# A change to a kernel

A Trainium2 kernel in raw Bass. Each change is traced through the code before it is run; then its result is given, and at the end why.

## The inputs

From the reference program:

~~~python
D_MODEL = 1024
BATCH = 1
SEQ = 1024
DEPTH = 1
CTX_LEN = 256
GRID_W = 64
D_MIX = D_MODEL
GLA_WIDTH = D_MIX // 2
CONV_WIDTH = D_MIX // 4
POOL_WIDTH = D_MIX - GLA_WIDTH - CONV_WIDTH
GLA_HEADS = 4
GLA_DV = GLA_WIDTH // GLA_HEADS
GLA_DK = GLA_DV // 2
GLA_KEY_WIDTH = GLA_HEADS * GLA_DK
GATE_RANK = 16
GATE_TAU = 16.0
CHUNK = 64
CONV_K = 3
CONV_HEADS = 4
POOL_WINDOWS = (2, 4, 8, 16)
POOL_GROUP = POOL_WIDTH // len(POOL_WINDOWS)
D_FF = 4 * D_MODEL
N_MOD = 6
EPS = 1e-6
Q_OFF = 0
K_OFF = Q_OFF + GLA_KEY_WIDTH
V_OFF = K_OFF + GLA_KEY_WIDTH
G_OFF = V_OFF + GLA_WIDTH
R_OFF = G_OFF + 2 * GATE_RANK
CB_OFF = R_OFF + GLA_WIDTH
CC_OFF = CB_OFF + CONV_WIDTH
CH_OFF = CC_OFF + CONV_WIDTH
P_OFF = CH_OFF + CONV_WIDTH
IN_COLS = P_OFF + POOL_WIDTH
kernel_name = 'hybrid_gla_conv_pool_dit_trunk'
_drawn_inputs = setup_inputs
def setup_inputs(seed: int = 0) -> dict:
    key = jax.random.key(seed)
    ks = jax.random.split(key, 20)
    f32 = jnp.float32
    nrm = lambda k, shape, s: jax.random.normal(k, shape, f32) * s
    return {
        'x': nrm(ks[0], (BATCH, SEQ, D_MODEL), 1.0),
        'c': nrm(ks[1], (BATCH, D_MODEL), 1.0),
        'ctx': nrm(ks[2], (BATCH, CTX_LEN, D_MODEL), 1.0),
        'c_ctx': nrm(ks[3], (D_MODEL,), 1.0),
        'w_mod': nrm(ks[4], (DEPTH, D_MODEL, N_MOD * D_MODEL), 0.5 * D_MODEL ** -0.5),
        'b_mod': nrm(ks[5], (DEPTH, N_MOD * D_MODEL), 0.02),
        'norm1_w': 1.0 + nrm(ks[6], (DEPTH, D_MODEL), 0.02),
        'norm2_w': 1.0 + nrm(ks[7], (DEPTH, D_MODEL), 0.02),
        'w_in': nrm(ks[8], (DEPTH, D_MODEL, IN_COLS), D_MODEL ** -0.5),
        'gla_gate_w': nrm(ks[9], (DEPTH, 2, GATE_RANK, GLA_KEY_WIDTH), GATE_RANK ** -0.5),
        'gla_gate_b': jax.random.uniform(ks[10], (DEPTH, 2, GLA_KEY_WIDTH), f32, 1.0, 5.0),
        'gla_norm_w': 1.0 + nrm(ks[11], (DEPTH, GLA_DV), 0.02),
        'conv_w': nrm(ks[12], (DEPTH, CONV_K, CONV_WIDTH), CONV_K ** -0.5),
        'pool_w': nrm(ks[13], (DEPTH, len(POOL_WINDOWS), POOL_GROUP, POOL_GROUP), POOL_GROUP ** -0.5),
        'pool_scale': 1.0 + nrm(ks[14], (DEPTH, POOL_WIDTH), 0.02),
        'w_out': nrm(ks[15], (DEPTH, D_MIX, D_MODEL), D_MIX ** -0.5),
        'w_mlp1': nrm(ks[16], (DEPTH, D_MODEL, D_FF), D_MODEL ** -0.5),
        'w_mlp2': nrm(ks[17], (DEPTH, D_FF, D_MODEL), D_FF ** -0.5),
        'final_norm_w': 1.0 + nrm(ks[18], (D_MODEL,), 0.02),
    }
def setup_inputs(seed=0):
    import zlib
    import numpy as np
    out = dict(_drawn_inputs(seed))
    spreads = {}
    factors = {'norm1_w': 6.302,
     'norm2_w': 41.263,
     'gla_gate_w': 2.749,
     'gla_norm_w': 64.0,
     'pool_scale': 64.0,
     'final_norm_w': 8.427,
     'ctx': 5.58,
     'c_ctx': 8.0,
     'gla_gate_b': 3.481}
    for name, (base, spread) in spreads.items():
        noise = np.random.default_rng([zlib.crc32(name.encode()), seed]).standard_normal(out[name].shape)
        drawn = base * np.exp(spread * noise) if base else spread * noise
        out[name] = __import__('jax').numpy.asarray(drawn.astype(out[name].dtype))
    for name, factor in factors.items():
        out[name] = (out[name] * factor).astype(out[name].dtype)
    return out
~~~

## The kernel

This version passes the check below. Parts that the changes do not touch are left out, as marked.

~~~python
from contextlib import ExitStack
import concourse.bass as bass
from concourse import mybir
F32 = mybir.dt.float32
F32R = mybir.dt.float32r
U8 = mybir.dt.uint8
U32 = mybir.dt.uint32
ALU = mybir.AluOpType
ACT = mybir.ActivationFunctionType
P = 128
D = 1024
KT = D // P
# ... lines 13 to 16 left out
HEADS, DK, DV = 4, 64, 128
CH = 64
NCH = N // CH
# ... lines 20 to 23 left out
WINDOWS = (2, 4, 8, 16)
# ... lines 25 to 29 left out
KIB = 1024
# ... lines 31 to 34 left out
M_OF = {name: m for m, name in enumerate(MAIN)}
# ... lines 36 to 53 left out
def put_all(first, step, *jobs):
    for n, job in enumerate(jobs):
        put((first + step * n) // KT, (first + step * n) % KT, *job)
for _h in range(HEADS):
    for _i, _s in enumerate((2, 5, 7)):
# ... lines 59 to 65 left out
CHAIN_AT = (7 * 8 + 1, 9 * 8 - 2, 11 * 8 + 7, 12 * 8 + 7)
for _h in range(HEADS):
    put_all(CHAIN_AT[_h], 2, ("ch", _h, 0), ("ch", _h, 1), ("ch", _h, 2))
    put_all(CHAIN_AT[_h] + 5, 1, ("mx", _h, 0), ("mx", _h, 1))
# ... lines 70 to 83 left out
for _g, _q in enumerate((27, 53, 73, 93)):
# ... lines 85 to 97 left out
SMALL = [(_name, _j) for _j in range(KT // 2) for _name in ("rows", "turn")]
# ... lines 99 to 101 left out
S_OF = {job: s for s, job in enumerate(SMALL)}
# ... lines 103 to 111 left out
def hybrid_trunk(nc, wstream, wg_in, wm1, wm2, xt, ct, small_in, gw_in, out):
    ctx = ExitStack()
    with ctx:
        cursor = [(nc.sbuf_base + 63) // 64 * 64]
        def at(name, shape, dt, offset):
            return nc.alloc_sbuf_tensor_at(name, shape, dt, offset=offset)
# ... lines 118 to 129 left out
        wmod = [at(f"wmod{j}", [P, KT, HALF], F32, HA + place * KIB) for j, place in enumerate((0, 32, 16, 48))]
# ... lines 131 to 134 left out
        def col(name, rows=P):
            a, b = COLS[name]
            return small[0:rows, a:b]
        def one_col(name, i, rows=slice(0, P)):
            return small[rows, COLS[name][0] + i:COLS[name][0] + i + 1]
# ... lines 140 to 143 left out
        decay = at("decay", [P, HEADS, NCH], F32, area(4 * NCH * 4))
        STATE = area(4 * P * 4)
        state = at("state", [P, HEADS, DV], F32, STATE)
# ... lines 147 to 151 left out
        gw = at("gw", [P, HEADS, P], F32, EARLY)
        gw_parts = at("gw_parts", [P, HEADS, P], F32R, EARLY)
# ... lines 154 to 157 left out
        vct1 = at("vct1", [P, HEADS * DV], F32, VCT1)
        a_sum = at("a_sum", [P, 4, P], F32, VCT1)
        ZB = area(16 * KIB)
        ZC = area(16 * KIB)
        ZA = area(16 * KIB)
        ZD = area(8 * KIB)
        ZE = area(16 * KIB)
        ZT = area(16 * KIB)
        ZF = cursor[0]
        assert nc.sbuf_usable_end - ZF >= 18 * KIB, nc.sbuf_usable_end - ZF
        xs = at("xs", [P, KT, NA], F32, ZB)
        sq1 = at("sq1", [P, 2, NA], F32, ZA + 8 * KIB)
        acc1 = at("acc1", [P, NA], F32, ZA + 28 * KIB)
        rs1 = at("rs1", [P, NA], F32, ZF)
        mrow = at("mrow", [ROWS, 2, HALF], F32, ZF + 5 * KIB)
        silu_wide = at("silu_wide", [P, KT, 32], F32, ZE + 9 * KIB)
        fold = at("fold", [P, 2], F32, ZE + 10 * KIB)
        acc1b = at("acc1b", [P, NA], F32, ZA + 18 * KIB)
        c_hi = at("c_hi", [P, KT, NC], F32R, ZT)
        c_lo = at("c_lo", [P, KT, NC], F32R, ZT + 8 * KIB)
        qe = at("qe", [P, HEADS, N], F32, ZB)
        vtok = at("vtok", [P, TT, HEADS * DV], F32, ZC)
        ku = at("ku", [P, HEADS, N], F32, ZA)
        t1 = at("t1", [P, NA], F32, ZD)
        ktok = at("ktok", [P, 2, TT, P], F32, ZD)
        vtmp = at("vtmp", [P, NA], F32, ZE)
        mbuf = at("mbuf", [P, 2, N], F32, ZE + 8 * KIB)
        vct0 = at("vct0", [P, HEADS * DV], F32, ZE + 5 * KIB)
        ypool = at("ypool", [P, 2, N], F32, ZE)
        yconv = at("yconv", [P, 2, N], F32, ZE + 8 * KIB)
        tst = at("tst", [P, 2, NCH, DV], F32, ZT)
        zsb = at("zsb", [P, NA], F32R, ZF)
# ... lines 190 to 195 stand in the diff
        cpad = at("cpad", [P, NSEG, PADW], F32, ZF + 13 * KIB)
        zpad = at("zpad", [P, NSEG, SEG + 2], F32, ZF)
        rsig = at("rsig", [P, N], F32, ZF + 5 * KIB)
        sqo = at("sqo", [P, N], F32, ZF + 10 * KIB)
        rso = at("rso", [P, N], F32, ZF + 14 * KIB)
        early_hi = at("early_hi", [P, 2, N], F32R, ZA)
        early_lo = at("early_lo", [P, 2, N], F32R, ZA + 8 * KIB)
        X = at("X", [P, KT, N], F32, ZB)
        h_hi = at("h_hi", [P, KT, N], F32R, ZA)
        h_lo = at("h_lo", [P, KT, N], F32R, ZA + 32 * KIB)
        ZG = ZA + 64 * KIB
        assert nc.sbuf_usable_end - ZG >= 10 * KIB
        sq2 = at("sq2", [P, N], F32, ZG)
        acc2 = at("acc2", [P, N], F32, ZG + 4 * KIB)
        rs2 = at("rs2", [P, N], F32, ZG)
        xg = at("xg", [P, KT, N], F32, ZA + 32 * KIB)
        hid = at("hid", [P, 2, N], F32, ZG)
        part_sum = at("part_sum", [P, 2, 2, P], F32, ZG + 8 * KIB)
        sqx = at("sqx", [P, KT, N], F32, ZA)
        LATE = (SMALL_AT + NFIRST * 4 + 31) // 32 * 32
        raw1 = at("raw1", [P, KT, P], F32, LATE)
        t_tmp = at("t_tmp", [P, 2, HALF], F32, LATE + 8 * KIB)
        assert LATE + 12 * KIB <= ZB, (LATE, ZB)
        W_AT = [w_hi_at, w_lo_at, w_hi_at + 4 * KIB, w_lo_at + 4 * KIB, HA + 56 * KIB, HA + 60 * KIB, LATE + 4 * KIB]
        slots = [at(f"slot{n}", [P, 2, 2, 2, P], F32R, W_AT[n]) for n in range(NPART)]
        tset = [at(f"tset{n}", [P, 2, 2, HALF], F32R, HA + 8 * KIB * n) for n in range(NPART)]
        raw2 = at("raw2", [P, 4, HALF], F32, raw_at)
        raw2_quarters = raw2[:, :, :].rearrange("p (q i) (k l e) -> p q i k l e", q=2, k=2, l=2)
        main = ctx.enter_context(nc.psum_tensor("main", [P, 2, N], F32))
        ob = ctx.enter_context(nc.psum_tensor("ob", [P, N], F32))
        sm = ctx.enter_context(nc.psum_tensor("sm", [P, 2, HALF], F32))
        def sem(name):
            return ctx.enter_context(nc.semaphore(name))
# ... lines 229 to 242 left out
        masks_made = sem("masks_made")
        pads_made = sem("pads_made")
# ... lines 245 to 251 left out
        small_free = [sem("small_free0"), sem("small_free1")]
        c_exp = sem("c_exp")
        c_ready = sem("c_ready")
        wide_cleared = sem("wide_cleared")
        x_scaled = sem("x_scaled")
        ab_made = sem("ab_made")
        sq1_made = sem("sq1_made")
        acc1_made = sem("acc1_made")
        sums1_done = sem("sums1_done")
        rs1_made = sem("rs1_made")
        h1_made = sem("h1_made")
        h1_hi = sem("h1_hi")
        h1_lo = sem("h1_lo")
        gate_min = sem("gate_min")
        gate_log = sem("gate_log")
        gate_dif = sem("gate_dif")
        gate_exp = sem("gate_exp")
        summed = sem("summed")
        pooled = sem("pooled")
        mod_taken = sem("mod_taken")
        a_ready = sem("a_ready")
        o_done = sem("o_done")
        sqo_made = sem("sqo_made")
        rso_made = sem("rso_made")
        y_normed = sem("y_normed")
        r_log = sem("r_log")
        r_min = sem("r_min")
        r_sig = sem("r_sig")
        y_gated = sem("y_gated")
        mix_hi = sem("mix_hi")
# ... lines 282 to 288 stand in the diff
        sums2_done = sem("sums2_done")
        rs2_made = sem("rs2_made")
        h2_scaled = sem("h2_scaled")
        h2_scaled_pool = sem("h2_scaled_pool")
        xg_made = sem("xg_made")
        hid_hi = sem("hid_hi")
        lo_made = sem("lo_made")
        w1_loaded = sem("w1_loaded")
        w1_hi = sem("w1_hi")
        w1_lo = sem("w1_lo")
        w2_loaded = sem("w2_loaded")
        w2_sum = sem("w2_sum")
        w2_hi = sem("w2_hi")
        w2_lo = sem("w2_lo")
        hid_done = sem("hid_done")
        hid_relu = sem("hid_relu")
        hid_sq = sem("hid_sq")
        t_sum = sem("t_sum")
        t_hi = sem("t_hi")
        t_lo = sem("t_lo")
        prod_done = sem("prod_done")
        x_added = sem("x_added")
        sqx_summed = sem("sqx_summed")
        sq3_made = sem("sq3_made")
        acc3_made = sem("acc3_made")
        sums3_done = sem("sums3_done")
        rs3_made = sem("rs3_made")
        out_made = sem("out_made")
        out_scaled = sem("out_scaled")
        out_made_act = sem("out_made_act")
        dve_chain = sem("dve_chain")
        act_chain = sem("act_chain")
        pool_chain = sem("pool_chain")
# ... lines 322 to 332 left out
        def small_freed(s):
            return small_free[s % 2], s // 2 + 1
# ... lines 335 to 340 left out
        def by_tile(ap):
            return ap.rearrange("p (t e) -> p t e", e=DV)
        def y_gla(h):
            return vtok[:, :, h * DV:(h + 1) * DV]
# ... lines 345 to 369 left out
        def _(sp):
# ... lines 371 to 395 left out
            slot = {n: KT * (j + 1) + 1 for j, part in enumerate(IN_GATES) for n in part}
# ... lines 397 to 401 left out
            sp.wait_ge(o_done, 2 * HEADS)
# ... lines 403 to 436 left out
                    load_w1(at_next + 1)
            load_chunk(0, T_MLP, 0, T_MLP + 4, first=True)
            with sp.Fori(0, NCK // 2 - 1) as i:
                load_chunk(i * 2 + 1, i * 16 + T_MLP, 1, i * 16 + (T_MLP + 16))
                load_chunk(i * 2 + 2, i * 16 + (T_MLP + 16), 0, i * 16 + (T_MLP + 20))
            load_chunk(NCK - 1, T_MLP + 16 * (NFC - 1), 1, None, last=True)
            for n, half in enumerate((1, 0)):
                cols = slice(half * HALF, (half + 1) * HALF)
                for k in OUT_ORDER:
                    if k < OUT_DVE:
                        sp.wait_ge(out_made, n * OUT_DVE + k + 1)
                    else:
                        sp.wait_ge(out_made_act, n * (KT - OUT_DVE) + k - OUT_DVE + 1)
                    sp.dma_start(out[k][:, cols], X[:, k, cols]).then_inc(out_stored, 16)
            sp.wait_ge(out_stored, 16 * 2 * KT)
        @block.gpsimd
        def _(pool):
            link = chain(pool, pool_chain)
            pool.memset(silu_wide[:, :, :], 0.0).then_inc(wide_cleared, 1)
            pool.wait_ge(small_in_done, 16)
            link(pool.memset(gmask[:, :], 1))
            pool.memset(gmask[:, 0:N + 1:CH], 0).then_inc(masks_made, 1)
            pool.wait_ge(wg_loaded, 16)
            hi, lo = wg_parts[:, :, 0:2 * RANK], wg_parts[:, :, 2 * RANK:4 * RANK]
            link(pool.tensor_scalar(hi, wg[:, :, :], 1.0, None, ALU.mult))
            pool.tensor_tensor(lo, wg[:, :, :], hi.bitcast(F32), ALU.subtract).then_inc(wg_split, 1)
            def split(b, n, linked):
                pool.tensor_tensor(w_hi[:, b, :, :], raw[:, b, :, :], ones.unsqueeze(1).broadcast_to([P, KT, P]),
                                   ALU.mult).then_inc(linked, 1)
# ... lines 466 to 472 stand in the diff
                                       ALU.subtract).then_inc(split_done, 1)
                if PROJ[t] == "P0":
                    pool.wait_ge(small_done, S_OF[("cs", 1)] + 1)
                    pool.wait_ge(gate_exp, HEADS)
                    pool.memset(a_f[:, :, :], 0.0)
                    pool.memset(a_b[:, :, :], 0.0)
                    pool.memset(upad[:, :, :], 0.0).then_inc(pads_made, 1)
                if t >= 2 and PROJ[t - 2] in ("P0", "P1"):
                    i = int(PROJ[t - 2][1])
                    pool.wait_ge(summed, i + 1)
                    pool.wait_ge(masks_loaded, 16)
                    y = ypool[:, i, :].rearrange("p (s t) -> p s t", t=SEG)
                    a = COLS["inv"][0] + i * SEG
                    link(pool.tensor_tensor(y, y, small[:, a:a + SEG].unsqueeze(1).broadcast_to([P, NSEG, SEG]), ALU.mult))
                    pool.tensor_tensor(y, y, upad[:, :, 9:9 + SEG], ALU.subtract).then_inc(pooled, 1)
                    if i == 1:
                        pool.wait_ge(pooled, 2)
                        pool.memset(zpad[:, :, :], 0.0).then_inc(pads_made, 1)
                if t == 0:
                    pool.wait_ge(wg_split, 1)
                    link(pool.memset(pmask[:, :, :], 1))
                    pool.memset(pmask[:, :, 0], 0).then_inc(masks_made, 1)
            pool.wait_ge(split_done, T_OUT)
            for t in (T_OUT, T_OUT + 1):
                pool.wait_ge(raw_loaded[t % 2], 16 * (t // 2 + 1))
                pool.wait_ge(tile_done, stream_free(t - 2))
                split(t % 2, t + 1, hi_made)
            def split_pairs(first, last):
                with pool.Fori(first, last) as i:
# ... lines 502 to 506 left out
            def scale_blocks(half):
                cols = slice(half * HALF, (half + 1) * HALF)
                pool.wait_ge(rs2_made, half + 1)
                for k in H2_POOL[half]:
                    pool.wait_ge(xg_made, xg_count(k, half))
                    pool.tensor_tensor(xg[:, k, cols], xg[:, k, cols], rs2[:, cols], ALU.mult).then_inc(h2_scaled_pool, 1)
# ... lines 513 to 518 left out
            def part_sums(v, first=False):
# ... lines 520 to 524 left out
                pool.tensor_tensor(held, a21, a22, ALU.add).then_inc(w2_sum, 1)
# ... lines 526 to 536 left out
            for m in range(1, 4):
# ... lines 538 to 540 left out
                pool.tensor_tensor(sqx_sum, sqx[:, 0, :] if m == 1 else sqx_sum, sqx[:, m, :], ALU.add).then_inc(sqx_summed, 1)
            for n, half in enumerate((1, 0)):
                cols = slice(half * HALF, (half + 1) * HALF)
                pool.wait_ge(rs3_made, n + 1)
                for k in range(OUT_DVE, KT):
                    pool.tensor_tensor(X[:, k, cols], X[:, k, cols], rs2[:, cols], ALU.mult).then_inc(out_scaled, 1)
        @block.tensor
        def _(pe):
# ... lines 549 to 552 left out
            def product(bank, slot, parts, order=range(KT), ready=None, after=None):
                for n, k in enumerate(order):
# ... lines 555 to 565 left out
            def half_product(bank, slot, parts, half, order=range(KT), ready=None, within=None):
                for n, k in enumerate(order):
# ... lines 568 to 577 left out
            def squares_summed(acc_made, nth, s_out, half):
                pe.wait_ge(acc_made, KT + half)
                cols = slice(half * HALF, (half + 1) * HALF)
# ... lines 581 to 583 left out
            def context_product(m, w_h, w_l, rows):
                for k in range(KT):
                    for w, x, begin, end in ((w_h, c_hi, k == 0, False), (w_h, c_lo, False, False),
                                             (w_l, c_hi, False, k == KT - 1)):
                        ins = pe.matmul(ob[0:rows, (m % 2) * HALF:(m % 2) * HALF + NC], w(k), x[:, k, :],
                                        start=begin, stop=end)
                return ins
            def modulation_rows(j):
                s = S_OF[("rows", j)]
                if s >= 2:
                    pe.wait_ge(*small_freed(s - 2))
# ... lines 595 to 600 left out
            def modulation_turned(j):
                s = S_OF[("turn", j)]
                if s >= 2:
                    pe.wait_ge(*small_freed(s - 2))
                pe.wait_ge(*small_freed(S_OF[("rows", j)]))
# ... lines 606 to 611 left out
            for n, (squares, ready, count) in enumerate(((acc1, acc1_made, 4), (acc1b, acc1_made, KT - 1),
# ... lines 613 to 623 left out
            def begin_small(job):
                s = S_OF[job]
                pe.wait_ge(*small_freed(s - 2))
# ... lines 627 to 649 left out
            def context_state(p):
                b = begin_small(("cs", p))
                pe.wait_ge(*small_freed(S_OF[("kc", p)]))
                pe.wait_ge(*small_freed(S_OF[("vt", 3, 2)]))
                for hh in range(2):
                    h = 2 * p + hh
                    for q, v in enumerate((vct0, vct1)):
                        ins = pe.matmul(sm[:, b, hh * DV:(hh + 1) * DV], kctok[:, h, q, :], v[:, h * DV:(h + 1) * DV],
                                        start=(q == 0), stop=(q == 1))
                ins.then_inc(small_done, 1)
            def updates(h, n):
                b = begin_small(("u", h, n))
                for i in range(2):
                    pe.wait_ge(*small_freed(S_OF[("kt", h, i)]))
                    pe.wait_ge(*small_freed(S_OF[("vt", 3, i)]))
                rows = slice((n % 2) * CH, (n % 2 + 1) * CH)
                for q, c in enumerate(chunks_of(n)):
                    ins = pe.matmul(sm[:, b, q * DV:(q + 1) * DV], ktok[rows, h % 2, c // 2, :],
                                    vtok[rows, c // 2, h * DV:(h + 1) * DV], start=True, stop=True)
                ins.then_inc(small_done, 1)
            def scores(h, i, d):
                b = begin_small(("A", h, i, d))
                rows = slice(d * DK, (d + 1) * DK)
                pe.wait_ge(*main_freed(M_OF[f"Q{h // 2}"]))
                for q in range(4):
                    t = slice((4 * i + q) * P, (4 * i + q + 1) * P)
                    ins = pe.matmul(sm[:, b, q * P:(q + 1) * P], ku[rows, h, t], qe[rows, h, t], start=True, stop=True)
                ins.then_inc(small_done, 1)
            def outputs(h, i):
# ... lines 679 to 686 left out
                for q in range(4):
                    t = 4 * i + q
                    pe.matmul(ob[:, t * P:(t + 1) * P], vtok[:, t, h * DV:(h + 1) * DV], a_sum[:, q, :],
                              start=(q == 0), stop=False, skip_group_check=True)
                    for n in (2 * t, 2 * t + 1):
                        ins = pe.matmul(ob[:, n * CH:(n + 1) * CH], tst[:, h % 2, n, :], qe[:, h, n * CH:(n + 1) * CH],
# ... lines 693 to 727 left out
            def first_products(k):
                pe.wait_ge(h1_lo, k + 1)
                begin, end = k == 0, k == KT - 1
                def both(m, rows, w, x, c, b, e):
                    for half in range(2):
                        pe.matmul(main[rows, m, half * HALF:(half + 1) * HALF], w,
                                  x[:, k, half * HALF:(half + 1) * HALF], start=b, stop=e)
                    return pe.matmul(ob[rows, m * HALF:m * HALF + NC], w, c[:, k, :], start=b, stop=e)
                steps = [lambda: both(0, slice(0, 4 * RANK), wg_parts[:, k, :], a_hi, c_hi, begin, end),
                         lambda: both(0, slice(0, 2 * RANK), wg_parts[:, k, 0:2 * RANK], a_lo, c_lo, False, False)]
                for step in reversed(steps) if end else steps:
                    ins = step()
                if end:
                    ins.then_inc(tile_done, 1)
                for w, x, c, b, e in ((w_hi, a_hi, c_hi, begin, False), (w_hi, a_lo, c_lo, False, False),
                                      (w_lo, a_hi, c_hi, False, end)):
                    ins = both(1, slice(0, P), w[:, 0, k, :], x, c, b, e)
# ... lines 745 to 757 left out
            for t, name in enumerate(PROJ[1:], 1):
# ... lines 759 to 810 left out
            def second_products(s, c, first):
                v7, v14 = c * (2 * NPART) + s * NPART, c * (2 * NPROD) + s * NPROD
                for j, (acc, _, _, begins) in enumerate(PARTS):
# ... lines 814 to 823 left out
                    for q in range(2):
                        if j in ADDS_TO:
                            pe.wait_ge(x_added, v14 + (2 * ADDS_TO[j] + q + 1))
                        for kp in range(2):
                            if s == 0 and q == 0:
                                pe.wait_ge(t_lo, c * (2 * NPART) + (NPART * kp + j + 1))
                            for n, (w, x) in enumerate(((0, 0), (0, 1), (1, 0))):
# ... lines 831 to 847 left out
            for n, half in enumerate((1, 0)):
                cols = slice(half * HALF, (half + 1) * HALF)
# ... lines 850 to 854 left out
        def _(act):
# ... lines 856 to 869 left out
            def copy_rows(j):
                s = S_OF[("rows", j)]
                act.wait_ge(small_done, s + 1)
                if j >= 2:
                    act.wait_ge(small_done, S_OF[("turn", j - 2)] + 1)
# ... lines 875 to 912 left out
            def v_to_tokens(h, i):
                s = S_OF[("vt", h, i)]
                act.wait_ge(small_done, s + 1)
                if i < 2:
                    act.activation(vtok[:, 4 * i:4 * i + 4, h * DV:(h + 1) * DV],
                                   sm[:, s % 2, :].rearrange("p (t e) -> p t e", t=4), ACT.Copy).then_inc(small_free[s % 2], 1)
                else:
                    act.activation(vct0[:, h * DV:(h + 1) * DV], sm[:, s % 2, 0:DV], ACT.Copy)
                    act.activation(vct1[:, h * DV:(h + 1) * DV], sm[:, s % 2, DV:2 * DV], ACT.Copy).then_inc(small_free[s % 2], 1)
            def k_to_tokens(h, i):
                s = S_OF[("kt", h, i)]
                act.wait_ge(small_done, s + 1)
                act.activation(ktok[:, h % 2, 4 * i:4 * i + 4, :], sm[:, s % 2, :].rearrange("p (t e) -> p t e", t=4),
                               ACT.Copy).then_inc(small_free[s % 2], 1)
            def kc_to_tokens(p):
                s = S_OF[("kc", p)]
                act.wait_ge(small_done, s + 1)
                act.activation(kctok[:, 2 * p:2 * p + 2, :, :], sm[:, s % 2, :].rearrange("p (h q e) -> p h q e", h=2, q=2),
                               ACT.Copy).then_inc(small_free[s % 2], 1)
            def updates(h, n):
                s = S_OF[("u", h, n)]
                if n == 0:
                    act.wait_ge(*small_freed(S_OF[("cs", h // 2)]))
                    if h >= 2:
                        act.wait_ge(o_done, 2 * (h - 1))
                    act.activation(tst[0:DK, h % 2, 0, :], state[0:DK, h, :], ACT.Copy)
                    act.activation(tst[DK:P, h % 2, NCH - 1, :], state[DK:P, h, :], ACT.Copy)
                act.wait_ge(small_done, s + 1)
                src = sm[:, s % 2, :].rearrange("p (q e) -> p q e", q=4)
                c = chunks_of(n)
                a, b = (0, 3) if c[-1] == NCH - 1 else (0, 4)
                act.activation(tst[0:DK, h % 2, c[a] + 1:c[b - 1] + 2:2, :], src[0:DK, a:b], ACT.Copy)
# ... lines 945 to 951 stand in the diff
            def outputs(h, i):
                if i == 1:
                    act.wait_ge(o_done, 2 * (h + 1))
                    act.wait_ge(summed, 2)
                    if h >= 1:
                        act.wait_ge(y_normed, h)
                    act.activation(sqo[:, :], ob[:, :], ACT.Square).then_inc(sqo_made, 1)
            def head_sums(h, i):
                s = S_OF[("ns", h, i)]
                act.wait_ge(small_done, s + 1)
                half = slice(i * HALF, (i + 1) * HALF)
                rsqrt(rso[:, half], sm[:, s % 2, :], DV, rso_made, small_freed(s))
            def pool_product(i, half):
                s = S_OF[("pl", i, half)]
                act.wait_ge(small_done, s + 1)
                act.activation(ypool[:, i, half * HALF:(half + 1) * HALF], sm[:, s % 2, :], ACT.Copy,
                               scale=one_col("ps", i)).then_inc(small_free[s % 2], 1)
            jobs = {"vt": v_to_tokens, "kt": k_to_tokens, "kc": kc_to_tokens, "u": updates, "mx": decay_states, "O": outputs,
                    "ns": head_sums, "pl": pool_product}
            def after_g():
                act.wait_ge(tile_done, 1)
                act.wait_ge(x_scaled, KT)
                act.activation(zsb[0:32, 0:N], main[0:32, 0, :], ACT.Copy)
                act.activation(zsb[0:32, N:NA], ob[0:32, 0:NC], ACT.Copy).then_inc(z_copied, 1)
            def after_v(h, m):
                if h >= 1:
                    act.wait_ge(small_done, S_OF[("vt", h - 1, 2)] + 1)
                act.activation(vtmp[:, N:NA], ob[:, (m % 2) * HALF:(m % 2) * HALF + NC], ACT.Copy).then_inc(ctx_free[m % 2], 1)
                if h == 0:
# ... lines 981 to 993 left out
            def decays(j):
                act.wait_ge(gate_dif, j + 1)
                act.activation(decay[:, j, :], t2[:, CH - 1:N:CH], ACT.Exp, scale=1.0 / TAU)
# ... lines 997 to 999 left out
            def after_p(i, m):
                act.wait_ge(pads_made, 1)
# ... lines 1002 to 1005 left out
            def after_cc(i, m):
                act.wait_ge(pads_made, 2)
# ... lines 1008 to 1011 left out
            def after_r(h, m):
                act.wait_ge(pads_made, 2)
# ... lines 1014 to 1024 left out
            for t, name in enumerate(PROJ):
                if 2 <= t + 1 < NPROJ:
                    weight_high(t + 1)
                for k in range(KT):
                    for job in PLAN.get((t, k), ()):
                        if job[0] in jobs:
                            jobs[job[0]](*job[1:])
                        if job == ("vt", HEADS - 1, 0):
                            decays(HEADS - 1)
# ... lines 1034 to 1041 left out
            for n, k in enumerate(MIX_ORDER):
                if n == 0:
                    act.wait_ge(o_done, 2 * HEADS)
# ... lines 1045 to 1052 left out
            def residual_squares(m0, acc_made, sq_made, nth, sums_done, rs_made, between, after):
# ... lines 1054 to 1064 left out
                def square_half(k, half, s_out):
                    cols = slice(half * HALF, (half + 1) * HALF)
                    act.activation(sq2[:, cols], X[:, k, cols], ACT.Square).then_inc(s_out, 1)
                def scale_half(k, half):
                    if nth == 0:
                        cols = slice(half * HALF, (half + 1) * HALF)
# ... lines 1071 to 1092 left out
            def high(half, k):
# ... lines 1094 to 1097 left out
                cols = slice(half * HALF, (half + 1) * HALF)
# ... lines 1099 to 1132 left out
            def chunk(c, first=False, last=False):
                one, two = slice(0, HALF), slice(HALF, N)
# ... lines 1135 to 1140 left out
                for kp in range(2):
# ... lines 1142 to 1147 left out
                    hidden_part(c, 3 * kp + 1, t, slice(0, N))
# ... lines 1149 to 1185 left out
            for m in range(4):
                square_out(NPROD, m, slice(0, N))
            for half, reads in ((1, (7, 8, 9, 10)), (0, (11, 12, 13, 14))):
                for read, m in zip(reads, (4, 6, 5, 7)):
                    square_out(NPROD + read, m, slice(half * HALF, (half + 1) * HALF))
            def scale_out(n, half):
                cols = slice(half * HALF, (half + 1) * HALF)
# ... lines 1193 to 1195 left out
            for n, half in enumerate((1, 0)):
                act.wait_ge(sums3_done, n + 1)
                rsqrt(rs2[:, half * HALF:(half + 1) * HALF], bank(2 + n), D, rs3_made)
            for n, half in enumerate((1, 0)):
                scale_out(n, half)
        @block.vector
        def _(dve):
            link = chain(dve, dve_chain)
            tt, ts, stt = dve.tensor_tensor, dve.tensor_scalar, dve.scalar_tensor_tensor
            dve.wait_ge(c_exp, 1)
            link(ts(csig[:, :], csig[:, :], 1.0, None, ALU.add))
            link(dve.reciprocal(csig[:, :], csig[:, :]))
            tt(silu_c[:, :], csig[:, :], col("cc"), ALU.mult)
            dve.wait_ge(wide_cleared, 1)
            tt(silu_wide[:, :, 0:2], csig[:, :].rearrange("p (k v) -> p k v", v=2),
               col("cc").rearrange("p (k v) -> p k v", v=2), ALU.mult)
            link(tt(fold[:, :], ident[:, 0:2], ident[:, 32:34], ALU.add))
            tt(fold[:, :], fold[:, :], ident[:, 64:66], ALU.add).then_inc(c_ready, 1)
            def modulation(j):
                s = S_OF[("turn", j)]
                dve.wait_ge(small_done, s + 1)
                for q in range(2):
                    i = 2 * j + q
                    ts(ab1[:, i, 0:2], sm[:, s % 2, 4 * q:4 * q + 2], one_col("bmod", i), None, ALU.add)
                    ins = ts(ab1[:, i, 2:4], sm[:, s % 2, 4 * q + 2:4 * q + 4], one_col("bmod", KT + i), 1.0, ALU.add, ALU.add)
                ins.then_inc(small_free[s % 2], 1)
                dve.wait_ge(*small_freed(s))
                ts(ab1[:, 2 * j, 2:4], ab1[:, 2 * j, 2:4], one_col("n1", 2 * j), None, ALU.mult)
                ts(ab1[:, 2 * j + 1, 2:4], ab1[:, 2 * j + 1, 2:4], one_col("n1", 2 * j + 1), None, ALU.mult).then_inc(ab_made, 1)
                dve.wait_ge(ab_made, j + 1)
            for k in range(KT - 1):
# ... lines 1227 to 1230 left out
                else:
                    ins = tt(acc[:, :], acc[:, :], sq1[:, k % 2, :], ALU.add)
                ins.then_inc(acc1_made, 1)
                dve.wait_ge(acc1_made, k + 1)
            def low1(k):
                dve.wait_ge(h1_hi, k + 1)
                dve.wait_ge(small_done, S_OF[("rows", 1 if k < KT // 2 else 3)] + 1)
# ... lines 1238 to 1240 left out
                else:
                    stt(out=a_lo[:, k, :], in0=xs[:, k, 0:N], scalar=ab1[:, k, 0:1], in1=a_hi[:, k, :].bitcast(F32),
                        op0=ALU.add, op1=ALU.subtract)
                    stt(out=c_lo[:, k, :], in0=xs[:, k, N:NA], scalar=ab1[:, k, 1:2], in1=c_hi[:, k, :].bitcast(F32),
                        op0=ALU.add, op1=ALU.subtract).then_inc(h1_lo, 1)
            dve.wait_ge(rs1_made, 1)
            def scale1(k):
                if k < SHIFTED_FIRST:
                    tt(xs[:, k, :], xs[:, k, :], rs1[:, :], ALU.mult).then_inc(x_scaled, 1)
                else:
                    stt(out=xs[:, k, 0:N], in0=xs[:, k, 0:N], scalar=ab1[:, k, 2:3], in1=rs1[:, 0:N], op0=ALU.mult, op1=ALU.mult)
                    stt(out=xs[:, k, N:NA], in0=xs[:, k, N:NA], scalar=ab1[:, k, 3:4], in1=rs1[:, N:NA], op0=ALU.mult,
                        op1=ALU.mult).then_inc(x_scaled, 1)
# ... lines 1254 to 1264 left out
            low1(1)
            low1(2)
            low1(3)
            modulation(2)
            scale1(4)
            scale1(5)
            low1(4)
            modulation(3)
            low1(5)
            scale1(6)
            scale1(7)
            low1(6)
            dve.wait_ge(gw_rounded, 1)
            tt(gw_parts[64:96, :, :], gw[64:96, :, :], gw_hi[64:96, :, :].bitcast(F32), ALU.subtract).then_inc(gw_split, 1)
            low1(KT - 1)
            weight_low(1)
            dve.wait_ge(tile_done, 1)
            dve.tensor_copy(zsb[96:128, 0:N], main[32:64, 0, :])
            dve.tensor_copy(zsb[96:128, N:NA], ob[32:64, 0:NC])
            dve.wait_ge(z_copied, 1)
            tt(zsb[32:64, 0:N], main[0:32, 0, :], zsb[0:32, 0:N].bitcast(F32), ALU.subtract).then_inc(main_free[0], 1)
            tt(zsb[32:64, N:NA], ob[0:32, 0:NC], zsb[0:32, N:NA].bitcast(F32), ALU.subtract).then_inc(ctx_free[0], 1)
            def context_state(p):
                s = S_OF[("cs", p)]
                dve.wait_ge(small_done, s + 1)
                dve.tensor_copy(state[:, 2 * p:2 * p + 2, :], sm[:, s % 2, 0:2 * DV].rearrange("p (h e) -> p h e", h=2)).then_inc(small_free[s % 2], 1)
                dve.wait_ge(*small_freed(s))
            def chain_states(h, part):
                if part == 0:
                    for i in (2, 3):
# ... lines 1295 to 1307 stand in the diff
                dve.wait_ge(masks_loaded, 16)
                dst, mask = ((a_f, "maskf"), (a_b, "maskb"))[d]
                dve.copy_predicated(dst[:, :, :], col(mask).bitcast(U32).unsqueeze(1).broadcast_to([P, 4, P]),
                                    sm[:, s % 2, :].rearrange("p (t q) -> p t q", t=4)).then_inc(small_free[s % 2], 1)
                dve.wait_ge(*small_freed(s))
                if d == 1:
                    if 2 * h + i >= 1:
                        dve.wait_ge(o_done, 2 * h + i)
                    tt(a_sum[:, :, :], a_f[:, :, :], a_b[:, :, :], ALU.add).then_inc(a_ready, 1)
                    dve.wait_ge(a_ready, 2 * h + i + 1)
            def head_sums(h, i):
                if i == 1:
                    dve.wait_ge(rso_made, 2 * (h + 1))
                    tt(y_gla(h), by_tile(ob[:, :]), by_tile(rso[:, :]), ALU.mult).then_inc(y_normed, 1)
                    dve.wait_ge(y_normed, h + 1)
            def mod_product(g):
                s = S_OF[("md", g)]
                dve.wait_ge(small_done, s + 1)
                a = COLS["bmod"][0] + (2 + g) * KT
                tt(mods[:, g, :], sm[:, s % 2, 0:KT], small[:, a:a + KT], ALU.add).then_inc(small_free[s % 2], 1)
                dve.wait_ge(*small_freed(s))
                if g == 2:
                    link(stt(out=gain2[:, :], in0=mods[:, 2, :], scalar=1.0, in1=col("n2"), op0=ALU.add, op1=ALU.mult))
            jobs = {"cs": context_state, "ch": chain_states, "A": scores, "ns": head_sums, "md": mod_product}
            def gates(j):
                m = M_OF[f"g{j}"]
                dve.wait_ge(tile_done, m + 1)
                ts(t1[:, 0:N], main[:, m % 2, :], one_col("gb", j), 0.0, ALU.add, ALU.min)
                ts(t1[:, N:NA], ob[:, (m % 2) * HALF:(m % 2) * HALF + NC], one_col("gb", j), 0.0, ALU.add,
                   ALU.min).then_inc(gate_min, 1)
# ... lines 1338 to 1342 left out
                dve.wait_ge(masks_made, 1)
                link(dve.tensor_tensor_scan(out=t2[:, :], data0=gmask[:, :], data1=t1[:, :], initial=0.0,
                                            op0=ALU.mult, op1=ALU.add))
                f, b = slice(0, DK), slice(DK, P)
                chunks = t2[f, 0:N].rearrange("p (n t) -> p n t", t=CH)
                tt(ku[f, j, :].rearrange("p (n t) -> p n t", t=CH), chunks[:, :, CH - 1:CH].broadcast_to([DK, NCH, CH]),
                   chunks, ALU.subtract)
                ts(kuc[f, j, :], t2[f, N:NA], -1.0, t2[f, NA - 1:NA], ALU.mult, ALU.add)
# ... lines 1351 to 1353 left out
            def add_modulation(n):
                g, k = n // KT, n % KT
                dve.wait_ge(mbuf_loaded[n % 2], 16 * (n // 2 + 1))
                if k == 0:
                    if g >= 1:
                        dve.wait_ge(small_done, S_OF[("md", g - 1)] + 1)
                    ins = ts(macc[:, :], mbuf[:, n % 2, :], silu_c[:, 2 * k:2 * k + 1], None, ALU.mult)
                else:
                    dve.wait_ge(mod_taken, n)
                    ins = stt(out=macc[:, :], in0=mbuf[:, n % 2, :], scalar=silu_c[:, 2 * k:2 * k + 1],
                              in1=macc[:, :], op0=ALU.mult, op1=ALU.add)
                ins.then_inc(mod_taken, 1)
            def halves(p):
                return [(2 * p + hh, slice(hh * DK, (hh + 1) * DK), slice(d * DK, (d + 1) * DK))
                        for hh in range(2) for d in range(2)]
            def after_k(p, m):
                dve.wait_ge(gate_exp, 2 * p + 2)
                for h, rows, place in halves(p):
                    ins = tt(ku[place, h, :], main[rows, m % 2, :], ku[place, h, :], ALU.mult)
                ins.then_inc(main_free[m % 2], 1)
                for h, rows, place in halves(p):
                    ins = tt(kuc[place, h, :], ob[rows, (m % 2) * HALF:(m % 2) * HALF + NC], kuc[place, h, :], ALU.mult)
                ins.then_inc(ctx_free[m % 2], 1)
            def after_q(p, m):
                for h, rows, place in halves(p):
                    ins = stt(out=qe[place, h, :], in0=main[rows, m % 2, :], scalar=float(DK) ** -0.5,
                              in1=qe[place, h, :], op0=ALU.mult, op1=ALU.mult)
                ins.then_inc(main_free[m % 2], 1)
            def after_p(i, m):
                dve.wait_ge(*main_freed(m))
                dve.wait_ge(masks_made, 2)
                if i == 1:
                    dve.wait_ge(summed, 1)
                link(dve.tensor_tensor_scan(out=cpad[:, :, :].rearrange("p s t -> p (s t)"),
                                            data0=pmask[:, :, :].rearrange("p s t -> p (s t)"),
                                            data1=upad[:, :, :].rearrange("p s t -> p (s t)"), initial=0.0,
                                            op0=ALU.mult, op1=ALU.add))
                y = ypool[:, i, :].rearrange("p (s t) -> p s t", t=SEG)
                for r in range(2):
                    rows, w = slice(64 * r, 64 * r + 64), WINDOWS[2 * i + r]
                    last = tt(y[rows], cpad[rows, :, 8 + w // 2:8 + w // 2 + SEG], cpad[rows, :, 8 - w // 2:8 - w // 2 + SEG],
                              ALU.subtract)
                last.then_inc(summed, 1)
            def after_ch(i, m):
                dve.wait_ge(*main_freed(M_OF[f"CC{i}"]))
                z = zpad[:, :, 1:1 + SEG]
                tt(z, z, main[:, m % 2, :].rearrange("p (s t) -> p s t", t=SEG), ALU.mult).then_inc(main_free[m % 2], 1)
                dve.wait_ge(*main_freed(m))
                y = yconv[:, i, :].rearrange("p (s t) -> p s t", t=SEG)
                link(ts(y, zpad[:, :, 0:SEG], one_col("cw", 3 * i), None, ALU.mult))
                for j in (1, 2):
                    link(stt(out=y, in0=zpad[:, :, j:j + SEG], scalar=one_col("cw", 3 * i + j), in1=y,
                             op0=ALU.mult, op1=ALU.add))
            def after_cb(i, m):
                tt(yconv[:, i, :], main[:, m % 2, :], yconv[:, i, :], ALU.mult).then_inc(main_free[m % 2], 1)
            def log_sigmoid(h):
# ... lines 1410 to 1412 left out
                stt(out=rsig[:, :], in0=main[:, m % 2, :], scalar=0.0, in1=rsig[:, :], op0=ALU.min,
                    op1=ALU.subtract).then_inc(r_min, 1)
            def gated(h):
                m = M_OF[f"R{h}"]
                dve.wait_ge(r_sig, h + 1)
                tt(rsig[:, :], main[:, m % 2, :], rsig[:, :], ALU.mult).then_inc(main_free[m % 2], 1)
                dve.wait_ge(*main_freed(m))
                stt(out=y_gla(h), in0=y_gla(h), scalar=col("gnw"), in1=by_tile(rsig[:, :]), op0=ALU.mult,
                    op1=ALU.mult).then_inc(y_gated, 1)
# ... lines 1422 to 1428 left out
            for t, name in enumerate(PROJ):
# ... lines 1430 to 1438 left out
                if name == "P0":
                    dve.wait_ge(pads_made, 1)
# ... lines 1441 to 1450 left out
            def residual(m0, g, acc_made, sq_made, nth, between, after):
                dve.memset(acc2[:, :], 0.0).then_inc(acc_made, 1)
                dve.wait_ge(acc_made, 1)
                def add(i, b):
                    dve.wait_ge(tile_done, i * 2 + (m0 + b + 1))
                    xk = X[:, bass.ds(i * 2 + b, 1), :]
                    stt(out=xk, in0=main[:, 1 - b:2 - b, :], scalar=mods[:, g, bass.ds(i * 2 + b, 1)], in1=xk,
                        op0=ALU.mult, op1=ALU.add).then_inc(main_free[1 - b], 1)
                    dve.wait_ge(sq_made, i * 2 + (b + 1))
                    tt(acc2[:, :], acc2[:, :], sq2[:, :], ALU.add).then_inc(acc_made, 1)
                    dve.wait_ge(acc_made, i * 2 + (b + 2))
                with dve.Fori(0, KT // 2 - 1) as i:
                    for b in range(2):
                        add(i, b)
                def add_half(k, half, s_out):
                    cols = slice(half * HALF, (half + 1) * HALF)
                    stt(out=X[:, k, cols], in0=main[:, (k + 1) % 2, cols], scalar=mods[:, g, k:k + 1], in1=X[:, k, cols],
                        op0=ALU.mult, op1=ALU.add).then_inc(s_out, 1)
                def sum_half(half):
                    cols = slice(half * HALF, (half + 1) * HALF)
                    dve.wait_ge(sq_made, KT - 1 + half)
                    tt(acc2[:, cols], acc2[:, cols], sq2[:, cols], ALU.add).then_inc(acc_made, 1)
# ... lines 1473 to 1486 left out
            def scale(half, k):
                cols = slice(half * HALF, (half + 1) * HALF)
                dve.wait_ge(xg_made, xg_count(k, half))
                tt(xg[:, k, cols], xg[:, k, cols], rs2[:, cols], ALU.mult).then_inc(h2_scaled, 1)
            def low(half, n):
                k = H_ORDER[n]
                cols = slice(half * HALF, (half + 1) * HALF)
                dve.wait_ge(hid_hi, half * KT + n + 1)
                stt(out=h_lo[:, k, cols], in0=xg[:, k, cols], scalar=mods[:, 1, k:k + 1],
                    in1=h_hi[:, k, cols].bitcast(F32), op0=ALU.add, op1=ALU.subtract).then_inc(lo_made, 1)
# ... lines 1497 to 1500 left out
            def next_blocks():
                for n, k in enumerate(H2_DVE[0][2:5]):
# ... lines 1503 to 1512 left out
            for n, k in enumerate(H2_DVE[1]):
# ... lines 1514 to 1552 left out
            def read(c, s, j):
                acc, row, half, _ = PARTS[j]
                cols = slice(half * HALF, (half + 1) * HALF)
                at = c * (2 * NPROD) + s * NPROD
                for q in range(2):
# ... lines 1558 to 1561 left out
                    stt(out=X[:, m, cols], in0=product_bank(s, acc, q), scalar=mods[:, 3, m:m + 1], in1=X[:, m, cols],
                        op0=ALU.mult, op1=ALU.add).then_inc(x_added, 1)
# ... lines 1564 to 1613 left out
            def sum_out(n, sq, m, cols):
# ... lines 1615 to 1617 left out
                tt(acc2[:, cols], acc2[:, cols], sqx[:, m, cols], ALU.add).then_inc(acc3_made, 1)
            one, two = slice(0, HALF), slice(HALF, N)
# ... lines 1620 to 1628 left out
            def scale_out(n, half):
                cols = slice(half * HALF, (half + 1) * HALF)
                dve.wait_ge(rs3_made, n + 1)
                for k in range(OUT_DVE):
                    stt(out=X[:, k, cols], in0=X[:, k, cols], scalar=one_col("fw", k), in1=rs2[:, cols], op0=ALU.mult,
                        op1=ALU.mult).then_inc(out_made, 1)
            for n, half in enumerate((1, 0)):
                scale_out(n, half)
def kernel(**inputs):
# ... lines 1638 to 1646 left out
    at = {}
    g_off = 2 * HEADS * DK + HEADS * DV
    rest = g_off + 2 * RANK
    for name, start in (("Q", 0), ("K", HEADS * DK), ("V", 2 * HEADS * DK), ("R", rest), ("CB", rest + HEADS * DV),
                        ("CC", rest + HEADS * DV + 256), ("CH", rest + HEADS * DV + 512), ("P", rest + HEADS * DV + 768)):
        at[name] = start
    stream = [tiles(w_in[:, at[n[:-1]] + P * int(n[-1]):at[n[:-1]] + P * int(n[-1]) + P]) for n in PROJ]
    stream.append(tiles(a["w_out"][0]))
    for c in range(NFC):
        cols = slice(c * CK, (c + 1) * CK)
# ... lines 1657 to 1662 left out
    same = (token[:, None] // CH) == (token[None, :] // CH)
    t = np.arange(SEG)
    inv = np.zeros((P, 2, SEG), np.float32)
    for g, w in enumerate(WINDOWS):
# ... lines 1667 to 1669 left out
    for g in range(4):
        r = slice(64 * (g % 2), 64 * (g % 2) + 64)
        pw[r, g // 2, r] = a["pool_w"][0, g]
    parts = {
        "cc": np.stack([by_feature(a["c"][0]), by_feature(a["c_ctx"])], axis=2),
        "bmod": by_feature(a["b_mod"][0]), "n1": by_feature(a["norm1_w"][0]), "n2": by_feature(a["norm2_w"][0]),
        "fw": by_feature(a["final_norm_w"]), "gb": a["gla_gate_b"][0].reshape(2, HEADS, DK).transpose(0, 2, 1).reshape(P, HEADS),
# ... lines 1677 to 1687 left out
    gw = np.zeros((2, RANK, HEADS, 2, DK), np.float32)
    for d in range(2):
        gw[d, :, :, d] = a["gla_gate_w"][0, d].reshape(RANK, HEADS, DK)
# ... lines 1691 to 1702 left out
~~~

## The check

Each version is built for the chip and then run in the instruction-level simulator with its race detector on. The run must end, and the outputs must be finite and agree with the reference within bounds. A version can fail by a data race, a semaphore race, a deadlock, NaN or inf, wrong values, a read of memory that it has not written, or a refusal by the build. The simulator fills memory that was never written with NaN and refuses most reads of bytes that still belong to an earlier tile.

## Change 1, to the kernel above

~~~diff
--- before.py
+++ after.py
@@ -190,6 +190,7 @@
         kctok = at("kctok", [P, HEADS, 2, P], F32, ZF)
         kuc = at("kuc", [P, HEADS, NC], F32, ZF + 9 * KIB)
         macc = at("macc", [P, N], F32, ZF + 5 * KIB)
+        scaled_state = at("scaled_state", [P, DV], F32, ZF + 9 * KIB + 256)
         t2 = at("t2", [P, NA], F32, ZF + 13 * KIB)
         gw_hi = at("gw_hi", [P, HEADS, P], F32R, ZF + 13 * KIB)
         upad = at("upad", [P, NSEG, PADW], F32, ZF)
@@ -282,7 +283,9 @@
         half_done = sem("half_done")
         res_half = sem("res_half")
         sq_last = sem("sq_last")
-        states_made = sem("states_made")
+        states_forward = sem("states_forward")
+        states_backward = sem("states_backward")
+        states_scaled = sem("states_scaled")
         states_decayed = sem("states_decayed")
         sq2_made = sem("sq2_made")
         acc2_made = sem("acc2_made")
@@ -466,7 +469,25 @@
                 pool.wait_ge(linked, n)
                 pool.tensor_tensor(w_lo[:, b, :, :], raw[:, b, :, :], w_hi[:, b, :, :].bitcast(F32),
                                    ALU.subtract).then_inc(split_done, 1)
+            def backward_states(h):
+                if h < HEADS - 1:
+                    pool.wait_ge(*((masks_made, 2), (pads_made, 1), (pads_made, 2))[h])
+                for i in (2, 3):
+                    pool.wait_ge(*small_freed(S_OF[("u", h, i)]))
+                for q in range(NCH - 1):
+                    c = NCH - 1 - q
+                    if q >= 1:
+                        pool.wait_ge(states_backward, (NCH - 1) * h + q)
+                    pool.tensor_tensor(scaled_state[DK:P, :], tst[DK:P, h % 2, c, :], decay[DK:P, h, c:c + 1].broadcast_to([DK, DV]),
+                                       ALU.mult).then_inc(states_scaled, 1)
+                    pool.wait_ge(states_scaled, (NCH - 1) * h + q + 1)
+                    pool.tensor_tensor(tst[DK:P, h % 2, c - 1, :], tst[DK:P, h % 2, c - 1, :], scaled_state[DK:P, :],
+                                       ALU.add).then_inc(states_backward, 1)
             for t in range(NPROJ):
+                for h in range(HEADS):
+                    if CHAIN_AT[h] // KT + 1 == t:
+                        backward_states(h)
+                        pool.wait_ge(states_backward, (NCH - 1) * (h + 1))
                 if t == 0:
                     pool.wait_ge(hi_made, 1)
                     pool.tensor_tensor(w_lo[:, 0, :, :], raw[:, 0, :, :], w_hi[:, 0, :, :].bitcast(F32),
@@ -945,7 +966,8 @@
                 a, b = (1, 4) if c[0] == 0 else (0, 4)
                 act.activation(tst[DK:P, h % 2, c[a] - 1:c[b - 1]:2, :], src[DK:P, a:b], ACT.Copy).then_inc(small_free[s % 2], 1)
             def decay_states(h, i):
-                act.wait_ge(states_made, 2 * (NCH - 1) * (h + 1))
+                act.wait_ge(states_forward, (NCH - 1) * (h + 1))
+                act.wait_ge(states_backward, (NCH - 1) * (h + 1))
                 for n in range(8 * i, 8 * i + 8):
                     ins = act.activation(tst[:, h % 2, n, :], tst[:, h % 2, n, :], ACT.Copy, scale=decay[:, h, n:n + 1])
                 ins.then_inc(states_decayed, 1)
@@ -1295,13 +1317,10 @@
                         dve.wait_ge(*small_freed(S_OF[("u", h, i)]))
                 steps = (NCH - 1) // 3
                 for q in range(steps * part, steps * (part + 1)):
-                    for d, (c, step) in enumerate(((q, 1), (NCH - 1 - q, -1))):
-                        rows = slice(d * DK, (d + 1) * DK)
-                        n = 2 * ((NCH - 1) * h + q) + d + 1
-                        if q >= 1:
-                            dve.wait_ge(states_made, n - 2)
-                        stt(out=tst[rows, h % 2, c + step, :], in0=tst[rows, h % 2, c, :], scalar=decay[rows, h, c:c + 1],
-                            in1=tst[rows, h % 2, c + step, :], op0=ALU.mult, op1=ALU.add).then_inc(states_made, 1)
+                    if q >= 1:
+                        dve.wait_ge(states_forward, (NCH - 1) * h + q)
+                    stt(out=tst[0:DK, h % 2, q + 1, :], in0=tst[0:DK, h % 2, q, :], scalar=decay[0:DK, h, q:q + 1],
+                        in1=tst[0:DK, h % 2, q + 1, :], op0=ALU.mult, op1=ALU.add).then_inc(states_forward, 1)
             def scores(h, i, d):
                 s = S_OF[("A", h, i, d)]
                 dve.wait_ge(small_done, s + 1)
~~~

### Trace

1. Hunks in order.
 - Allocation: `scaled_state` [128, 128] F32, 512 bytes per partition at ZF + 9 KiB + 256.
 - Semaphores: `states_made` goes; `states_forward`, `states_backward`, `states_scaled` come.
 - Pool: `backward_states(h)`, called at the start of an iteration of the `t` loop; touches `tst[64:128]`, `decay[64:128]`, `scaled_state[64:128]`.
 - Scalar: `decay_states` waits on two semaphores instead of one.
 - Vector: `chain_states` keeps only rows 0:64, counted by `states_forward`.

2. Bytes of `scaled_state`. It spans ZF+9472 to ZF+9984. `kuc` starts at ZF+9216 with [4, NC] F32. NC is 256, so each head takes 1024 bytes and head 0 has ZF+9216..10240. The overlap is therefore with `kuc` head 0, columns 64 to 191, and no other head. `macc` and `rsig` end at ZF+9216; `sqo` begins at ZF+10240; `t2` and `cpad` begin at ZF+13 KiB; `zpad`, 16 × 66 × 4 = 4224 bytes, stays at the bottom. `kctok` is 4 KiB from ZF. Of the printed tensors at that stage only `kuc` shares these bytes.

3. Can the Pool write them while `kuc` head 0 is still needed? Its last readers are the `("kc", 0)` products, which cover heads 0 and 1. PE's `context_state(0)` waits `small_freed(S_OF[("kc", 0)])`. Scalar `updates(0, 0)` waits `small_freed(S_OF[("cs", 0)])` before it copies. Pool waits `small_freed(S_OF[("u", 0, i)])` for i = 2, 3, which Scalar increments later still. So kc(0), then cs(0), then u(0,·), then Pool is a semaphore chain. Heads 2 and 3 of `kuc` may still be live, but their bytes start at ZF+11264. Closed by that chain.

4. Later tenants of the same bytes: areas ZA, ZD, ZE are 16, 8 and 16 KiB and ZT is 16, so ZF = ZA + 56 KiB and ZG = ZF + 8 KiB. `sq2` at ZG covers ZF+8..12 KiB, which includes `scaled_state`. Scalar writes it in `residual_squares`, after `decay_states(3, ·)` has waited `states_backward` >= 60. The 60th increment comes from the Pool add that last reads `scaled_state`. Ordered.

5. The Pool recurrence by hand, h = 0, NCH = 16. q = 0: c = 15, no wait inside; the mult writes `scaled_state` from `tst[15]`; `states_scaled` becomes 1 and is awaited; the add writes `tst[14]`; `states_backward` becomes 1. q = 1: waits `states_backward` 1, c = 14, scale and add into 13. q = 7: waits 7, c = 8. q = 14: waits 14, c = 1, `states_scaled` 15, writes `tst[0]`, backward 15. After the call, `pool.wait_ge(states_backward, 15)`. For h = 3 the q = 14 mult waits 59 and the add ends at 60. Thus the next mult, even across heads, never overwrites `scaled_state` under an add. The Trainium skill's GPSIMD page warns that consecutive Pool instructions are no barrier between cores; here each dependent pair has a completion wait.

6. Same arithmetic? Before: d = 1 used (NCH-1-q, -1), target c - 1, decay at c, mult then add. Now the same product is formed separately and added. Product in fp32 stored to F32, then an add: finite and equal up to rounding. No step is lost: 15 forward on Vector, q from 0 to 14 through three parts of 5, and 15 backward.

7. Vector's wait: `states_forward >= 15*h + q`. At h = 1, q = 1 it needs 16, reached by that head's q = 0. At q = 0 the `u` waits for i = 2, 3 stand. Scalar: 15(h+1) on each semaphore, exactly what the two engines give. Each semaphore has one incrementing engine, so neither engine's steps can satisfy the other's count.

8. Are `tst`'s inputs ready for the Pool? Row `tst[64:128, h%2, 15]` comes from Scalar's `state` copy at n = 0, the other rows from the four `u` copies. All precede Scalar's u(h,3) increment on one FIFO engine, and `begin_small` keeps lower slots earlier. `decay[:, h]` is written by Scalar's `decays(h)`; `decays(3)` is tied to `("vt", 3, 0)`, and `u` requires `vt(3, ·)`, so all decays are earlier in that queue. For h = 2, reuse of `tst[0]` is guarded by Scalar's `o_done` wait of 2. Vector's forward rows are partitions 0 to 63, disjoint from the Pool's.

9. Operand legality: all operands are SBUF, start at partition 64, F32. `decay[...c:c + 1]` is [64, 1] broadcast to [64, 128] through a free-dimension step of 0. GpSimd touches no PSUM here. The single row step in dim 0 meets the SBUF page's rule.

10. Can the new place in the Pool's queue deadlock? CHAIN_AT = 57, 70, 95, 103, so t = 8, 9, 12, 13. Head 0's chain is planned at (7,1), and `mx` at 62, 63 = (7,6), (7,7). Pool reaches t = 8 after making tile 7's low weights, waits u(0,3), which Vector's chain already expects by (7,1), and only then makes tile 8's lows. Nothing it waits on needs tile 8. Scalar at (7,6) may block on the Pool, but u(0,·) lies earlier in Scalar's order. Head 1: chain (8,6), `mx` (9,3), Pool t = 9. Head 2: chain (11,7), `mx` (12,4), Pool t = 12. Head 3: chain (12,7), `mx` (13,4), Pool t = 13. In each case the needed updates belong to an earlier tile than t, and the low weights of that tile came from earlier Pool iterations.

11. Self-waits: before head 1 the Pool waits `pads_made` 1, before head 2 `pads_made` 2, both its own increments. Are they issued by then? The first is in the iteration with `PROJ[t] == "P0"`, the second where `PROJ[t-2]` is P1. This needs P0 at tile 8 or earlier and P1 at 9 or earlier. The PROJ list is left out. Printed lines point that way: `a_f`, `a_b` are zeroed with the first pads, ahead of head 0's scores, and Scalar's `outputs(0, 1)` waits `summed` 2 before head 0's output can be normed. Head 0 follows its mix at slots 62, 63, and V, K, Q occupy eight tiles, so P0, P1 at 8, 9 or sooner fit. Not proved by a printed line. `masks_made` 2 is issued in t = 0, so head 0's wait closes.

12. With pads made after `backward_states(0)`, could head 0's scores block its updates? The updates come by (7,1), and scores need zeroed masks tied to P0. If P0 is before 8 the pads precede the chain in the Pool's queue; if at 8, scores are in tile 8 or later. No cycle either way.

13. Weighing: the riskiest access is `scaled_state` over `kuc` head 0, closed by kc(0), cs(0), u(0,3) and the Pool's wait. The remaining doubt is the hidden PROJ position behind the self-waits, which would give a deadlock. The forecast is that the version passes.

Verdict before the run: it passes the check (chance of passing: 80 in 100).

### Result

The version passed the check. It also gave the right result on a Trainium2 chip.

## Why change 1 passed

A near version failed with a data race:

~~~text
RaceCondition: Serialization hazard (Pool instruction with Q7 core 4 writing SBUF partitions 64-79 then Pool instruction with Q7 core 0 writing SBUF partitions 64-79): the earlier instruction is Pool instruction #13 and engine Pool is only synchronized with Pool instructions through #12 when the current instruction issues; two Q7 cores both reading, or both writing, the same 16 SBUF partitions at the same time can corrupt data and hang the Pool engine (seen on trn2 hardware). Make the Pool engine wait for the earlier instruction's completion before it issues the current one.
Earlier instruction:
[cut]
~~~

From that version to this one:

~~~diff
--- before.py
+++ after.py
@@ -471,4 +471,6 @@
                                    ALU.subtract).then_inc(split_done, 1)
             def backward_states(h):
+                if h < HEADS - 1:
+                    pool.wait_ge(*((masks_made, 2), (pads_made, 1), (pads_made, 2))[h])
                 for i in (2, 3):
                     pool.wait_ge(*small_freed(S_OF[("u", h, i)]))
@@ -486,4 +488,5 @@
                     if CHAIN_AT[h] // KT + 1 == t:
                         backward_states(h)
+                        pool.wait_ge(states_backward, (NCH - 1) * (h + 1))
                 if t == 0:
                     pool.wait_ge(hi_made, 1)
~~~

The easiest place to break was the boundary between full-height Pool work and `backward_states`. Pool cores are counted from the operand's start partition, a settled fact. In `pool.memset(pmask[:, :, 0], 0)` core 4 therefore serves partitions 64 to 79, while in the new operations on `scaled_state[DK:P, :]` and `tst[DK:P, ...]` core 0 serves them. The deciding rule comes from the near version's message: two cores both reading, or both writing, the same 16 partitions can corrupt data, so the earlier instruction's completion must be awaited. The buffers need not be the same. The Trainium skill's GPSIMD page adds that consecutive Pool instructions are no barrier.

The message names core 4 writing partitions 64-79, then core 0 writing them, with Pool synchronized only through #12. Its text is cut; #13 is likely the last `pmask` memset. The added wait holds head 0 for `masks_made` 2, head 1 for `pads_made` 1 and head 2 for `pads_made` 2. Afterwards `pool.wait_ge(states_backward, (NCH - 1) * (h + 1))` guards the opposite change, core 0 before core 4; no run here shows its removal alone. Head 3 gets no such entry wait: all pad work is done before head 2, so the printed loop gives the Pool no full-height instruction between the `states_backward` wait after head 2 and head 3.

The trace in hindsight. The forecast was right, but its reasons missed the main risk. Step 5 cited the no-barrier warning and applied it only to data dependence ("each dependent pair has a completion wait"). Step 9 noted the start at partition 64 without the shift of cores, and step 11 tested the entry waits only as possible deadlocks. Step 13 then ranked `scaled_state` over `kuc` as riskiest. Step 10 is false in one point: it has the Pool make the low weights of tiles 7 and 8, but the printed loop makes low weights only under `if t == 0:`, and Vector calls `weight_low`. Its conclusion of no deadlock stands, as the pass shows. Steps 8, 10, 11 and 12 leaned on slot numbers, stream lines or PROJ positions that are left out. The pass settles the deadlock doubt: the waits on `pads_made` are met.

To carry over. When Pool work moves to operands that start at another partition, check each switch to and from full-height Pool instructions for a completion wait, even where the buffers differ, because other cores then serve the same 16 partitions.
